# A change to a kernel

A Trainium2 kernel in raw Bass. Each change is traced through the code before it is run; then its result is given, and at the end why.

## The inputs

From the reference program:

~~~python
D_MODEL = 1024
BATCH = 1
SEQ = 2048
DEPTH = 1
DEC_BATCH = 8
DEC_SEQ = 8
PAST_LEN = 4096
PAGE_SIZE = 128
HEAD_DIM = 64
N_HEADS = D_MODEL // HEAD_DIM
SWA_HEADS = N_HEADS // 2
GDN_HEADS = N_HEADS - SWA_HEADS
SWA_KV_HEADS = 2
GQA_GROUP = SWA_HEADS // SWA_KV_HEADS
WINDOW = 128
ATTN_SCALE = HEAD_DIM ** -0.5
GDN_DK = HEAD_DIM
GDN_DV = HEAD_DIM
CONV_W = 4
GDN_CHUNK = 64
N_GROUPS = 8
EXPERTS_PER_GROUP = 8
N_EXPERTS = N_GROUPS * EXPERTS_PER_GROUP
TOP_K_IN_GROUP = 2
D_EXPERT = D_MODEL // 4
MOE_BLOCK = 128
EPS = 1e-6
SWA_Q = SWA_HEADS * HEAD_DIM
SWA_KV = SWA_KV_HEADS * HEAD_DIM
GDN_QK = GDN_HEADS * GDN_DK
GDN_V = GDN_HEADS * GDN_DV
GDN_CONV_CH = 2 * GDN_QK + GDN_V
D_MIX = SWA_Q + GDN_V
IN_SPLITS = (SWA_Q,
             SWA_Q + SWA_KV,
             SWA_Q + 2 * SWA_KV,
             SWA_Q + 2 * SWA_KV + GDN_CONV_CH,
             SWA_Q + 2 * SWA_KV + GDN_CONV_CH + GDN_V,
             SWA_Q + 2 * SWA_KV + GDN_CONV_CH + GDN_V + GDN_HEADS)
~~~

## The kernel

This version passes the check below. Parts that the changes do not touch are left out, as marked.

~~~python
import math
from contextlib import ExitStack
import numpy as np
import concourse.bass as bass
from concourse import mybir
F32 = mybir.dt.float32
I32 = mybir.dt.int32
U32 = mybir.dt.uint32
ALU = mybir.AluOpType
ACT = mybir.ActivationFunctionType
AX = mybir.AxisListType.X
P = 128
D = 1024
SEQ = 2048
NT = SEQ // P
ABSENT = 1 << 20
DB, DT = 8, 8
# ... lines 18 to 20 left out
H = 8
HD = 64
KVH = 2
W = 128
# ... lines 25 to 32 left out
NR = NG + NE
# ... lines 34 to 38 left out
STEPS = [2, 4, 8, 16]
BL = 32
# ... lines 41 to 46 left out
def constants():
# ... lines 48 to 71 left out
    row = np.arange(P)
# ... lines 73 to 99 left out
ROUTE_MIX = ROUTE["live"].stop
ROUTE_ALL = ROUTE["place0"].stop
class Chain:
    def __init__(self, eng, sem):
        self.eng, self.sem, self.base, self.n = eng, sem, 0, 0
# ... lines 105 to 114 left out
    def sb(self, name, shape, dt=F32):
        return self.enter_context(self.nc.sbuf_tensor(self.prefix + name, shape, dt))
# ... lines 117 to 148 left out
    def __init__(self, sem, n=1, short=None):
        self.sem, self.n = sem, n
        self.short = n if short is None else short
    def after(self, eng, t, k=None):
        if t >= 0:
            here = self.short if t == SAMPLES else self.n
            lost = self.n - self.short if t > SAMPLES else 0
            eng.wait_ge(self.sem, self.n * t - lost + (here if k is None else min(k, here)))
def project_in(nc, A, S):
    WK, WC, WZ, WV = H * HD, H * HD + KVH * HD, H * HD + KVH * HD + CC, 2 * H * HD + KVH * HD + CC
    WAB = WV + KVH * HD
    ST, SN = 4, SEQ // 4
# ... lines 161 to 175 left out
    with Phase(nc, "p1_") as ctx:
        sb, sem = ctx.sb, ctx.sem
        on = Once(ctx)
        two = range(2)
        def count(name, n=1):
            return Count(sem(name), n)
        w = sb("w", [P, KC, DIN])
        gain, ident, half = sb("gain", [P, D]), sb("ident", [P, P]), sb("half", [P, 2 * H])
# ... lines 184 to 209 left out
        sums = sb("sums", [P, SN])
# ... lines 211 to 226 left out
        ps = ctx.psum([P, 8, 512])
# ... lines 228 to 260 left out
        def _(sp):
            def load_x(t):
                if t >= 4:
                    turned.after(sp, t - 4 if t < 6 else t - 2)
                sp.dma_start(x_at(t)[0:n_rows(t)], rows(xp, t) if t < NT else xs).then_inc(
# ... lines 266 to 268 left out
            sp.dma_start(half[:], A["c_half"]).then_inc(on["consts_in"], 16)
            sp.dma_start(gain[:], A["norm_mix"].to_broadcast([P, D])).then_inc(on["consts_in"], 16)
            sp.dma_start(ident[:], A["c_ident"]).then_inc(on["consts_in"], 16)
# ... lines 272 to 287 left out
            sp.dma_start(log_rate[:], A["gdn_A_log"].to_broadcast([P, H])).then_inc(on["gates_in"], 16)
            sp.dma_start(shift[:], A["gdn_dt_bias"].to_broadcast([P, H])).then_inc(on["gates_in"], 16)
# ... lines 290 to 300 left out
            def store_samples():
                sp.wait_ge(on["us_ready"], 5)
                for g in range(6):
                    r = slice(g % 2 * NS, g % 2 * NS + NS)
                    for lo, hi, name, to in PIECES:
                        a, b = max(lo, 512 * g), min(hi, 512 * (g + 1))
                        if a < b:
                            src = us[r, g // 2, a - 512 * g:b - 512 * g]
                            c = slice(to + a - lo, to + b - lo)
                            dst = conv_s[:, CW - 1:, c] if name == "conv" else rows(S[name], NT, NS)[:, c]
                            sp.dma_start(dst, src).then_inc(on["us_out"], 16)
                ab_at = WAB - 512 * 5
                sp.dma_start(ab[0:NS, NT, :], us[NS:P, 2, ab_at:ab_at + 2 * H]).then_inc(on["ab_in"], 16)
# ... lines 314 to 327 left out
            def root_chain(s, step):
                if step == 0:
                    sums_kept.after(sp, s)
                    for g in range(4):
                        sp.dma_start(S["sums"][s, g], sums[32 * g:32 * g + 4]).then_inc(on["sums_out"], 16)
# ... lines 333 to 415 left out
            for b in two:
                sp.wait_ge(win_out[b], 16 * sum(3 if m == 4 else 1 for s in range(ST) for m in range(5)
                                                if win_users(s, m) % 2 == b))
                sp.wait_ge(z_out[b], 16 * NT // 2)
                sp.wait_ge(v_out[b], 16 * NT // 2)
# ... lines 421 to 423 left out
        def _(pool):
# ... lines 425 to 428 left out
            def root(t):
# ... lines 430 to 435 left out
                nc.gpsimd.tensor_tensor(rstd[b][0:r], ms[b][0:r], half[0:r, 0:1], ALU.pow).then_inc(rooted.sem, 1)
            for t in range(4):
                root(t)
            def sample_roots():
# ... lines 440 to 442 left out
                nc.gpsimd.tensor_tensor(s_root, s_root, half[0:NS], ALU.pow).then_inc(on["s_root_own"], 1)
# ... lines 444 to 460 left out
        def _(act):
# ... lines 462 to 502 left out
            def back(s, k):
# ... lines 504 to 544 left out
            for s in range(ST):
                for n in range(NJ + 1):
# ... lines 547 to 584 left out
                    if n == KEEP_AT:
                        sums_done.after(act, 2 * s + 1)
                        act.wait_ge(on["sums_out"], 64 * s)
                        nc.scalar.copy(sums[:], ps[:, 6, :]).then_inc(sums_kept.sem, 1)
# ... lines 589 to 593 left out
            nc.scalar.activation(log_rate[:], log_rate[:], ACT.Exp).then_inc(on["rate_ready"], 1)
            act.wait_ge(on["abs_ready"], 1)
            nc.scalar.activation(eg, eg, ACT.Exp, scale=-1.0).then_inc(on["exps_ready"], 1)
            act.wait_ge(on["exps_ready"], 1)
            nc.scalar.activation(eg, eg, ACT.Ln, bias=1.0).then_inc(on["log_ready"], 1)
            act.wait_ge(on["soft_ready"], 1)
            nc.scalar.activation(gb[:, :, H:2 * H], eg[:, :, H:], ACT.Exp, scale=-1.0).then_inc(on["gb_ready"], 1)
        @block.vector
        def _(dve):
# ... lines 603 to 612 left out
            def convolve(s, i, c, job):
                q = 12 * s + i
                src = ext[q % 3]
# ... lines 616 to 643 left out
            def back(s, k):
# ... lines 645 to 666 left out
            def sample_conv():
# ... lines 668 to 670 left out
                part = s_tmp.rearrange("p c (b t) -> p c b t", b=DB)
                nc.vector.tensor_tensor(out, s_ext[:, :, :, 0:DT], taps[0], ALU.mult).then_inc(on["s_taps"], 1)
                for k in range(1, CW):
                    nc.vector.tensor_tensor(part, s_ext[:, :, :, k:k + DT], taps[k], ALU.mult).then_inc(on["s_taps"], 1)
# ... lines 675 to 684 left out
            def sample_wide():
                dve.wait_ge(on["s_rooted"], 1)
                for u in (1, 0):
                    nc.vector.tensor_copy(s_wide[u], bc(s_root[:, u * H:(u + 1) * H], [NS, H, HD], 2)).then_inc(on["s_widened"], 1)
# ... lines 689 to 755 left out
        def _(pe):
# ... lines 757 to 791 left out
            def back(s, k):
# ... lines 793 to 869 left out
            tr(ps[:, 6, 0:CW * CC // P], taps_in, ident[0:CW * CC // P, 0:CW * CC // P]).then_inc(on["taps_turned"], 1)
# ... lines 871 to 916 left out
class Signal:
    def __init__(self, sem, n, ahead=1):
        self.sem, self.n, self.ahead = sem, n, ahead
    def back(self, i, d):
# ... lines 921 to 923 left out
    def part(self, i, k):
# ... lines 925 to 927 left out
def bc(ap, shape, axis):
    return ap.unsqueeze(axis).to_broadcast(shape)
# ... lines 930 to 940 left out
        self.sums, self.tops = sums[:, 0:n], cut(tops, 0, (n, NG + 1))
# ... lines 942 to 947 left out
        self.both = cut(both, 0, (n + 1, NE))
        self.bias, self.route = bias, route
    def const(self, name):
        return self.route[:, ROUTE[name]]
class Pick:
# ... lines 953 to 955 left out
        own, red, tt, c = self.own, self.red, self.eng.tensor_tensor, self.c
# ... lines 957 to 962 left out
    def shift(self, lg, shifted):
        tt, c = self.eng.tensor_tensor, self.c
        lg9 = lg.rearrange("p n (g e) -> p n g e", e=EPG)
        self.red(c.tops, lg9, ALU.max)
        tt(c.ex, lg9, bc(c.tops, [P, c.n, NG + 1, EPG], 3), ALU.subtract).then_inc(shifted, 1)
    def pick_group(self):
        own, red, tt, c = self.own, self.red, self.eng.tensor_tensor, self.c
# ... lines 970 to 977 left out
        own, red, tt, c = self.own, self.red, self.eng.tensor_tensor, self.c
# ... lines 979 to 989 left out
        own, tt, c = self.own, self.eng.tensor_tensor, self.c
# ... lines 991 to 994 left out
        own, tt, c = self.own, self.eng.tensor_tensor, self.c
# ... lines 996 to 1002 left out
        own, red, tt, c = self.own, self.red, self.eng.tensor_tensor, self.c
# ... lines 1004 to 1013 left out
    both = c.both.rearrange("p t e -> p (t e)")
    mm(out[:, 0:(n + 1) * NE], upto[:], both, start=True, stop=False)
    for d in range(1, n + 1):
        ins = mm(out[:, d * NE:(n + 1) * NE], ones[:], both[:, 0:(n + 1 - d) * NE], start=False, stop=(d == n))
    return ins
def mix_prompt(nc, A, S, O, K):
    GH, KV = H * HD, KVH * HD
    NL = len(STEPS)
    NQ, SI = NT + 1, SAMPLES
    with Phase(nc, "p3_") as ctx:
        sb, sem = ctx.sb, ctx.sem
        on = Once(ctx)
        two = range(2)
        def count(name, n=1, short=None):
            return Count(sem(name), n, short)
# ... lines 1029 to 1033 left out
        ident = K["ident"]
        upto, after, ones = (sb(n, [P, P]) for n in ("upto", "after", "ones"))
        blocks = sb("blocks", [P, NL + 2, BL])
        band, band0 = sb("band", [P, 2 * W]), sb("band0", [P, 2 * W])
# ... lines 1038 to 1043 stand in the diff
        aq = [sb(f"aq{b}", [P, 4, P]) for b in two]
        ak = [sb(f"ak{b}", [P, 2, 2 * W]) for b in two]
        av = [sb(f"av{b}", [P, 2, KVH * HD]) for b in two]
# ... lines 1047 to 1049 left out
        gt, dec = sb("gt", [P, H, P]), sb("dec", [P, H, P])
        lt = [sb(f"lt{b}", [P, H, P]) for b in two]
        qkt = [sb(f"qkt{b}", [P, H, P]) for b in two]
        inv, turned, yc = (sb(n, [P, H, BL]) for n in ("inv", "turned", "yc"))
# ... lines 1054 to 1069 left out
        s_upto, s_after, own_seq = (sb(n, [P, k]) for n, k in (("s_upto", P), ("s_after", P), ("own_seq", DB)))
# ... lines 1071 to 1080 left out
        e_all = oo[:].rearrange("p h d -> p (h d)")[:, 0:NT * H].rearrange("p (t h) -> p t h", t=NT)
# ... lines 1082 to 1084 left out
        bias, route = keys_flat[:, 6 * NE:6 * NE + NR], keys_flat[:, 6 * NE + NR:6 * NE + NR + ROUTE_MIX]
        choices = [Choice(hi - lo, vc_flat[:, 0:360], vc_flat[:, 360:365], vc_flat[:, 365:410], vc_flat[:, 410:425],
                          vc_flat[:, 425:585], vc_flat[:, 585:745], kct_flat[:, 0:640], kct_flat[:, 640:1024], bias, route)
# ... lines 1088 to 1094 left out
            return lg[:, t % 10, :]
        s_prod = oo[:].rearrange("p h d -> p (h d)").rearrange("p (c m t) -> p c m t", c=2, m=4)
        ps = ctx.psum([P, 8, 512], "ps")
# ... lines 1098 to 1104 stand in the diff
        p_ready, pn_ready = count("p_ready"), count("pn_ready", 2)
        pt_act, pt_vec, state_own = count("pt_act", 2, 1), count("pt_vec", 2, 1), count("state_own", 1, 0)
        mixt_act, hsq_ready, hnt_act, lg_ready = (count(n) for n in ("mixt_act", "hsq_ready", "hnt_act", "lg_ready"))
        r_ready, r2_ready, qs_read, o_ready, state_ready, oss_ready, mix_ready = (count(n) for n in (
            "r_ready", "r2_ready", "qs_read", "o_ready", "state_ready", "oss_ready", "mix_ready"))
        lt_ready, qk_read, qkt_ready, zs_ready = (count(n) for n in ("lt_ready", "qk_read", "qkt_ready", "zs_ready"))
        yc_ready, inv_ready, turned_ready = count("yc_ready", NL, 2), count("inv_ready", NL + 1, 3), count(
# ... lines 1112 to 1118 stand in the diff
            "proj_done", 2)
# ... lines 1120 to 1127 stand in the diff
                 (gain_o[HD:P], A["gdn_norm_w"].rearrange("o (d u) -> (o d) u", u=1))]
        WEIGHTS = [(w_out[v * HD:(v + 1) * HD, 2 * a:2 * a + 2],
                    w_window[v * GH // 2:(v + 1) * GH // 2].rearrange("(j a d) n -> a d j n", a=2, d=HD)[a])
                   for v in two for a in two]
        WEIGHTS += [(w_out[:, 4:8], w_delta.rearrange("(c p) n -> p c n", p=P)),
                    (gain, A["norm_ffn"].to_broadcast([P, D])),
                    (w_route[:, :, 0:NG], A["w_router_group"][0].rearrange("(c p) n -> p c n", p=P)),
                    (w_route[:, :, NG:], A["w_router_expert"][0].rearrange("(c p) n -> p c n", p=P))]
        FIRST_IN, SECOND_IN, THIRD_IN, WEIGHTS_IN = (16 * len(x) for x in (FIRST, SECOND, THIRD, WEIGHTS))
        SMALL_S = [(s_upto, A["c_s_upto"]), (s_after, A["c_s_after"]), (own_seq, A["c_s_own"]),
# ... lines 1138 to 1142 left out
        SAMPLES_IN = 16 * len(SMALL_S)
# ... lines 1144 to 1153 left out
        def data(t):
            return NT if t == SI else t if t < SI else t - 1
# ... lines 1156 to 1159 left out
        def block_of(b):
            return slice(b * BL, b * BL + BL)
        def half_of(k):
            return slice((k % 2) * HD, (k % 2) * HD + HD)
# ... lines 1164 to 1167 left out
        def _(sp):
            def load(dst, src, sem):
                sp.dma_start(dst if isinstance(dst, bass.AP) else dst[:], src).then_inc(sem, 16)
# ... lines 1171 to 1199 left out
            def load_x(t):
# ... lines 1201 to 1203 left out
                else:
                    load(x, rows(A["x_prompt"][0], data(t)), x_in.sem)
# ... lines 1206 to 1219 left out
            for dst, src in COPIES:
                sp.dma_start(dst, src).then_inc(on["copied"], 16)
# ... lines 1222 to 1249 left out
        def _(pool):
            nc.gpsimd.memset(state[:], 0.0).then_inc(on["cleared"], 1)
            for b in two:
# ... lines 1253 to 1263 stand in the diff
                pool.wait_ge(on["e_ready"], 2)
                kdv_done.after(pool, t - 2)
                if t == SI:
                    pool.wait_ge(on["s_exps"], 1)
                left = es[:, H:] if t == SI else e_left[:, data(t), :]
                nc.gpsimd.tensor_tensor(kd[b][:], kv[b][:, 0], bc(left, [P, H, HD], 2), ALU.mult
                                        ).then_inc(kd_ready.sem, 1)
            def own_gates():
                pool.wait_ge(on["samples_in"], SAMPLES_IN)
                nc.gpsimd.tensor_tensor(g_own[:], bc(gates[0:NS, NT, 0:H], [NS, DB, H], 1), bc(own_seq[0:NS], [NS, DB, H], 2),
# ... lines 1274 to 1288 left out
            def output_roots(t):
# ... lines 1290 to 1292 left out
                nc.gpsimd.tensor_tensor(r8[:], ms8[:], half[:, 0:H], ALU.pow).then_inc(r8_ready.sem, 1)
            def layer_root(t):
# ... lines 1295 to 1297 left out
                nc.gpsimd.tensor_tensor(hr[:], hms[:], half[:, 0:1], ALU.pow).then_inc(hr_ready.sem, 1)
# ... lines 1299 to 1301 left out
            def red(out, src, op):
                size, tt = src.shape[-1], nc.gpsimd.tensor_tensor
                while size > 2:
# ... lines 1305 to 1312 left out
                    src = half_at
# ... lines 1314 to 1336 left out
            def send_rows(g, first, last):
# ... lines 1338 to 1340 left out
                for n in range(first, last):
                    t, k = n // 2, n % 2
                    r, at = n_rows(lo + t), ROUTE["rowid"].start + 2 * (lo + t) + k
                    pool.wait_ge(K["ids_out"], 16 * (2 * lo + n))
# ... lines 1345 to 1359 stand in the diff
                if t in SEND_AT:
                    send_rows(*SEND_AT[t])
# ... lines 1362 to 1369 left out
        @block.scalar
        def _(act):
# ... lines 1372 to 1384 stand in the diff
                    return
                yc_done.after(act, t)
                x_done.after(act, t, NL)
                nc.scalar.copy(yc[:].rearrange("p h e -> p (h e)"), ps[:, 0, 0:H * BL]).then_inc(far_ready.sem, 1)
            def spread_inverse(t):
# ... lines 1390 to 1392 left out
                for q in two:
                    even, odd = block_of(2 * q), block_of(2 * q + 1)
                    nc.scalar.copy(invt[b][even, :, 0:BL], turned[even])
                    nc.scalar.copy(invt[b][odd, :, BL:], turned[odd])
# ... lines 1397 to 1404 left out
            def probabilities(t):
                nmax_ready.after(act, t)
                if t == SI:
                    for n in range(4):
                        nc.scalar.activation(s_s[:, n, :], s_s[:, n, :], ACT.Exp, bias=nm8[:, n:n + 1], accum_out=sum8[:, n:n + 1])
                    nc.scalar.activation(sm8[:, 0:4], sm8[:, 0:4], ACT.Exp).then_inc(p_ready.sem, 1)
# ... lines 1411 to 1414 left out
                nc.scalar.activation(sm8[:], sm8[:], ACT.Exp).then_inc(p_ready.sem, 1)
# ... lines 1416 to 1461 left out
            def layer_square(t):
                h_ready.after(act, t)
                r = n_rows(t)
                act.dma_start(rows(S["h"], data(t), r), h[0:r]).then_inc(h_out.sem, 16)
# ... lines 1466 to 1469 left out
            def turned_hn(t):
                hn_ready.after(act, t)
                r = n_rows(t)
                act.dma_start(rows(S["hn"], data(t), r), hn[0:r].rearrange("p c q -> p (c q)")).then_inc(hn_out.sem, 16)
# ... lines 1474 to 1495 left out
            def exponents(g):
                act.wait_ge(on["shifted"], g + 1)
                nc.scalar.activation(choices[g].ex, choices[g].ex, ACT.Exp).then_inc(on["exps"], 1)
# ... lines 1499 to 1505 left out
            for dst, src in FIRST:
                act.dma_start(dst[:], src).then_inc(on["first_in"], 16)
            for dst, src in SECOND:
                act.dma_start(dst[:], src).then_inc(on["second_in"], 16)
            act.wait_ge(on["gates_done"], 1)
            flat = "p t h -> p (t h)"
            sums = ps[:, 0, 0:3 * NT * H].rearrange("p (n c) -> p n c", n=3)
            nc.scalar.activation(e_up[:].rearrange(flat), sums[:, 0], ACT.Exp).then_inc(on["e_ready"], 1)
            act.wait_ge(on["left_ready"], 1)
            nc.scalar.activation(e_left[:], e_left[:], ACT.Exp).then_inc(on["e_ready"], 1)
            nc.scalar.activation(e_all[:].rearrange(flat), sums[:, 2], ACT.Exp).then_inc(on["e_all_ready"], 1)
            act.wait_ge(on["e_all_ready"], 1)
            e_tot = e_all[:].rearrange("p t (m a) -> p a t m", a=2)
# ... lines 1519 to 1527 stand in the diff
                if t == SI:
                    sample_products()
                if back:
# ... lines 1531 to 1560 left out
        def _(dve):
# ... lines 1562 to 1565 left out
            def lower(t):
                b = t % 2
                kkqk_done.after(dve, t)
                dec_ready.after(dve, t)
                lv_done.after(dve, t - 2)
                for hf in two:
# ... lines 1572 to 1577 stand in the diff
                tt(odd_even(qkt[b][:]), kkqk[:, :, :, 1, :], odd_even(dec[:]), ALU.mult).then_inc(qk_read.sem, 1)
            def causal(t):
                b = t % 2
                qk_read.after(dve, t)
                if t == SI:
                    dve.wait_ge(on["samples_in"], SAMPLES_IN)
                tt(qkt[b][:], qkt[b][:], bc((s_upto if t == SI else upto)[:], [P, H, P], 1), ALU.mult).then_inc(qkt_ready.sem, 1)
            def small(bank):
                return ps[:, bank, 0:H * BL].rearrange("p (h e) -> p h e", h=H)
# ... lines 1587 to 1590 left out
            def first_inverse(t):
# ... lines 1592 to 1595 left out
                tt(inv[:], small(0), bc(blocks[:, 0, :], [P, H, BL], 1), ALU.mult).then_inc(on["pair_own"], 1)
                dve.wait_ge(on["pair_own"], t + 1)
                tt(inv[:], inv[:], bc(blocks[:, NL + 1, :], [P, H, BL], 1), ALU.add).then_inc(inv_ready.sem, 1)
                turn(t, 1)
            def level_products(t, n):
# ... lines 1601 to 1603 left out
                tt(yc[:], small(0), bc(blocks[:, n + 1, :], [P, H, BL], 1), ALU.mult).then_inc(yc_ready.sem, 1)
            def level_update(t, n):
# ... lines 1606 to 1608 left out
                tt(inv[:], inv[:], small(1), ALU.subtract).then_inc(inv_ready.sem, 1)
                turn(t, n + 2)
            def sample_terms():
# ... lines 1612 to 1621 left out
                tt(r[0:NS], kv[b][0:NS, 1], r[0:NS], ALU.subtract).then_inc(r_ready.sem, 1)
# ... lines 1623 to 1631 left out
            def state_terms(t):
# ... lines 1633 to 1644 left out
                tt(r[:], kv[b][:, 1], r[:], ALU.subtract).then_inc(r_ready.sem, 1)
                tt(state[:], state[:], bc(gtot[:, data(t), :], [P, H // 2, HD], 2), ALU.mult).then_inc(state_own.sem, 1)
# ... lines 1647 to 1668 left out
            def output_norm(t):
                b = t % 2
                r8_ready.after(dve, t)
                tt(o[:], o[:], bc(r8[:], [P, H, HD], 2), ALU.mult).then_inc(on["norm_own"], 1)
# ... lines 1673 to 1676 left out
            def mask(t, g):
# ... lines 1678 to 1682 left out
                if t == SI:
                    if g == 0:
                        dve.wait_ge(on["samples_in"], SAMPLES_IN)
# ... lines 1686 to 1688 left out
                stt(s[:, 4 * g:4 * g + 4, :], banks.rearrange("p a (j k) -> p (a j) k", j=2), ATT,
                    bc((band if t else band0)[:], [P, 4, 2 * W], 1), ALU.mult, ALU.add).then_inc(masked.sem, 1)
            def maxima(t):
# ... lines 1692 to 1709 left out
                tt(sm8[:], sinks[:], m8[:], ALU.subtract).then_inc(nmax_ready.sem, 1)
# ... lines 1711 to 1729 left out
            def window_output(t):
                pv_done.after(dve, t)
                proj_done.after(dve, t - 1)
                if t == SI:
# ... lines 1734 to 1737 left out
                    ins.then_inc(swa_mixed.sem, 1)
                    return
                nc.vector.tensor_copy(mixt[:, 0:4, :], ps[:, 7, :].rearrange("p (m t) -> p m t", m=4)
                                      ).then_inc(swa_mixed.sem, 1)
            def layer_sum(t, n):
# ... lines 1743 to 1747 left out
                tt(h[:, cols], ps[:, 7 - n, :], x[:, cols], ALU.add).then_inc(h_ready.sem, 1)
# ... lines 1749 to 1775 left out
            def count_experts(g):
# ... lines 1777 to 1779 left out
                if lo <= SI < hi:
                    own(nc.vector.tensor_scalar(c.both[:, SI - lo, :], c.both[:, SI - lo, :], c.const("live"), None, ALU.mult))
                nc.vector.memset(c.both[:, c.n, :], 0.0).then_inc(on["both_ready"], 1)
            dve.wait_ge(on["gates_in"], 16)
# ... lines 1784 to 1793 stand in the diff
            for n in range(NL):
                level_products(0, n)
# ... lines 1796 to 1802 left out
            for t in range(NQ):
                front, back = t + 1 < NQ, t > 0
                state_terms(t)
                mask(t, 0)
                if front:
                    lower(t + 1)
                mask(t, 1)
# ... lines 1810 to 1817 left out
                    level_products(t + 1, 0)
                if back:
# ... lines 1820 to 1825 stand in the diff
                    picks[EXPERTS_AT[t]].pick_first()
                if front:
# ... lines 1828 to 1877 left out
            turned_hn(NQ - 1)
        @block.tensor
# ... lines 1880 to 1893 stand in the diff
                             kq[b][half_of(k), k // 2].rearrange("p c t -> p (c t)"), start=True, stop=True)
                ins.then_inc(kkqk_done.sem, 1)
            def diagonal_blocks(t):
                qk_read.after(pe, t)
                lt_ready.after(pe, t)
                for k in range(H):
                    for b in range(4):
                        ins = mm(ps[block_of(b), 0, k * BL:(k + 1) * BL], lt[t % 2][block_of(b), k, block_of(b)],
                                 blocks[block_of(b), NL + 1, :], start=True, stop=True)
# ... lines 1903 to 1941 left out
            def state_products(t):
# ... lines 1943 to 1948 left out
                if t == SI:
                    pe.wait_ge(on["samples_in"], SAMPLES_IN)
# ... lines 1951 to 1962 left out
                ins.then_inc(qs_done.sem, 1)
            def turn_products():
# ... lines 1965 to 1968 left out
                ins.then_inc(qs_done.sem, 1)
# ... lines 1970 to 1980 left out
            def new_values(t, part):
# ... lines 1982 to 1999 left out
                ins.then_inc((v1_done, lv_done, v_done)[part].sem, 1)
            def state_and_output(t):
# ... lines 2002 to 2004 left out
                for k in range(0 if t == SI else H):
                    ins = mm(ps[half_of(k), 5, (k // 2) * HD:(k // 2 + 1) * HD], kd[b][:, k, :], vn[:, k, :],
# ... lines 2007 to 2011 left out
                qkt_ready.after(pe, t)
# ... lines 2013 to 2015 left out
            def scores(t, g):
                b = t % 2
# ... lines 2018 to 2024 stand in the diff
                if t == SI:
                    flat = aq[b][:].rearrange("p m t -> p (m t)")
                    for d in range(4 * g, 4 * g + 4):
                        for v in two:
                            row, at = 64 * (d % 2) + 32 * v, d // 2 % 2 * (W + NS)
                            mm(ps[row:row + 32, 6 + g, at:at + W], flat[half_of(v), 32 * d:32 * d + 32], kct[half_of(v), d, :],
                               start=True, stop=True)
                            ins = mm(ps[row:row + 32, 6 + g, at + W:at + W + NS], flat[half_of(v), 32 * d:32 * d + 32],
                                     ak[b][half_of(v), 0, 0:NS], start=True, stop=True)
                    ins.then_inc(scored.sem, 1)
                    return
                for j in two:
                    for a in two:
                        ins = mm(ps[:, (4 if g else 6) + a, j * 256:(j + 1) * 256], aq[b][half_of(a), 2 * g + j, :],
                                 ak[b][half_of(a), 0 if g == a else 1, :], start=True, stop=True)
                ins.then_inc(scored.sem, 1)
# ... lines 2041 to 2097 left out
            def project(t, n, part):
# ... lines 2099 to 2104 left out
                for c in range(4 * part, 4 * part + 4):
                    ins = mm(ps[:, 7 - n, :], mixt[:, c, :], w_out[:, c, n * 512:(n + 1) * 512],
                             start=(c == 0), stop=(c == KC - 1))
                if part:
                    ins.then_inc(proj_done.sem, 1)
            def turn_hn(t):
                hn_ready.after(pe, t)
                for a in two:
                    for c in range(4):
                        ins = tr(ps[:, 4 + a, c * P:(c + 1) * P], hn[:, 4 * a + c, :], ident[:])
                    ins.then_inc(hnt_turned.sem, 1)
            def logits(t):
# ... lines 2117 to 2124 stand in the diff
                    pe.wait_ge(on["g_own_ready"], 1)
                    mm(ps[:, 7, P:P + H], s_upto[:], gates[:, NT, 0:H], start=True, stop=True)
                    mm(ps[:, 7, P + H:P + 2 * H], s_after[:], gates[:, NT, 0:H], start=True, stop=False)
                    mm(ps[:, 7, P + H:P + 2 * H], ident[:], gates[:, NT, 2 * H:], start=False, stop=True)
                    ins = mm(ps[:, 7, 2 * P:2 * P + DB * H], ones[0:NS, :], g_own[:].rearrange("p b h -> p (b h)"),
                             start=True, stop=True)
                if t in COUNT_AT:
                    pe.wait_ge(on["both_ready"], COUNT_AT[t] + 1)
                    ins = earlier(mm, ps[:, 7, P:], choices[COUNT_AT[t]], upto, ones)
                ins.then_inc(lg_done.sem, 1)
            pe.wait_ge(on["first_in"], FIRST_IN)
            pe.wait_ge(on["gates_in"], 16)
            for n, m in enumerate((upto, after, ones)):
# ... lines 2138 to 2154 stand in the diff
                front, back = t + 1 < NQ, t > 0
                state_products(t)
                scores(t, 0)
# ... lines 2158 to 2162 left out
                if back:
# ... lines 2164 to 2167 left out
                if back:
                    project(t - 1, 0, 0)
                new_values(t, 0)
                if back:
                    project(t - 1, 0, 1)
                if front:
                    diagonal_blocks(t + 1)
                new_values(t, 1)
# ... lines 2176 to 2181 stand in the diff
                    level_update(t + 1, 0)
                state_and_output(t)
                if front:
# ... lines 2185 to 2195 left out
                if back:
# ... lines 2197 to 2201 left out
                window_output(t)
                if front:
# ... lines 2204 to 2214 stand in the diff
                    turn_hn(t - 1)
                if front:
                    far_products(t + 1)
                if back and front:
# ... lines 2219 to 2221 left out
            h_ready.after(pe, NQ - 2)
            lg_ready.after(pe, NQ - 3)
            turn_mix(NQ - 1)
            for part in two:
                project(NQ - 1, 0, part)
# ... lines 2227 to 2241 left out
def moe(nc, A, S, O, K):
# ... lines 2243 to 2250 left out
    with Phase(nc, "p5_") as ctx:
        sb, sem = ctx.sb, ctx.sem
        on = Once(ctx)
# ... lines 2254 to 2259 left out
        two = range(2)
# ... lines 2261 to 2288 left out
        ident, w = K["ident"], K["w"]
        work = h_all[:].rearrange("p t d -> p (t d)")
        upto, ones, route = work[:, 6 * D:6 * D + P], work[:, 6 * D + P:6 * D + 2 * P], work[:, 7 * D:7 * D + ROUTE_ALL]
        bias = work[:, 8 * D:8 * D + NR]
# ... lines 2293 to 2320 left out
        half = sb("half", [P, 2 * H])
        ss, ms, rs = ([sb(f"{n}{c}", [P, 1]) for c in kept] for n in ("ss", "ms", "rs"))
        ps = ctx.psum([P, 8, 512])
# ... lines 2324 to 2343 left out
        def _(sp):
            for sig in signals:
                sp.sem_inc(sig.sem, sig.n * sig.ahead)
            sp.dma_start(bias[:, 0:NG], A["b_router_group"].to_broadcast([P, NG])).then_inc(on["bias_in"], 16)
# ... lines 2348 to 2351 left out
            sp.dma_start(upto, A["c_upto"]).then_inc(on["sums_in"], 16)
            sp.dma_start(ones, A["c_ones"]).then_inc(on["sums_in"], 16)
            sp.dma_start(lists, S["ids"][0:NE * PLACES].rearrange("(e b) c -> e b c", e=NE)[:, 0, :]).then_inc(on["lists_in"], 16)
            sp.dma_start(half[:], A["c_half"]).then_inc(on["tail_in"], 16)
            def load_weights(j, e, b):
                sp.wait_ge(gu_done.sem, gu_done.back(j, R))
                for t, (src, arrived) in enumerate(((wg, gate_in), (wu, up_in))):
                    sp.dma_start(w_gu[b][:, t].rearrange("p c f -> p (c f)"),
                                 src[bass.ds(e, 1)].rearrange("o (p c) f -> p (o c f)", p=P)).then_inc(arrived[b], 16)
                sp.wait_ge(down_done.sem, down_done.back(j, R))
# ... lines 2362 to 2379 left out
            with sp.Fori(NE - R, total, R) as i:
                for b in ring:
                    e = sp.value_load(owner[0:1, bass.ds(2 * (i + (b + R - NE)), 1)], min_val=0, max_val=NE - 1)
                    q = sp.value_load(owner[0:1, bass.ds(2 * (i + (b + 2 * R - NE)) + 1, 1)], min_val=0, max_val=NE * PLACES)
                    sp.wait_ge(homes_own.sem, homes_own.back(i + (b + R - NE), R))
# ... lines 2385 to 2391 left out
            sp.dma_start(h_all[:, early:NT, :], S["h"][early * P:SEQ].rearrange("(n p) d -> p n d", p=P)).then_inc(on["h_in"], 16)
            sp.dma_start(h_all[0:NS, NT, :], S["h"][SEQ:NTOK]).then_inc(on["h_in"], 16)
# ... lines 2394 to 2402 left out
            sp.dma_start(gain, A["norm_final"].unsqueeze(0).to_broadcast([P, D])).then_inc(on["tail_in"], 16)
            for t in range(2, CB):
                fetch(t)
            def store(t):
                sp.wait_ge(on["out_ready"], t + 1)
                sp.dma_start(rows(yp, t) if t < NT else ys, out[t % OB][0:n_rows(t)]).then_inc(stored[t % OB], 16)
# ... lines 2409 to 2416 left out
        def _(pool):
            def gather(j, b):
                pool.wait_ge(xt_ready.sem, xt_ready.back(j, R))
# ... lines 2420 to 2430 left out
            def gather_listed(j, b, arrived):
                ts, tt = nc.gpsimd.tensor_scalar, nc.gpsimd.tensor_tensor
                pool.wait_ge(xt_ready.sem, xt_ready.back(j, R))
                pool.wait_ge(raw_in[b], arrived)
                apart(pool, on["slots_ready"], 1)
                def step(k):
                    pool.wait_ge(step_own.sem, step_own.part(j + (-NE), k))
# ... lines 2438 to 2444 left out
                tt(none_f[:], none_f[:], spare[:, 1:2].to_broadcast([P, 4]), ALU.mult).then_inc(step_own.sem, 1)
# ... lines 2446 to 2449 left out
                tt(none_f[:], none_f[:], spare[:, 2:3].to_broadcast([P, 4]), ALU.add).then_inc(step_own.sem, 1)
# ... lines 2451 to 2509 left out
            def root(t):
# ... lines 2511 to 2514 left out
                nc.gpsimd.tensor_tensor(rs[c][0:r], ms[c][0:r], half[0:r, 0:1], ALU.pow).then_inc(on["rs_ready"], 1)
# ... lines 2516 to 2519 left out
        def _(act):
            act.wait_ge(on["shifted"], 1)
            nc.scalar.activation(last.ex, last.ex, ACT.Exp).then_inc(on["exps"], 1)
            def gate(j, b):
                act.wait_ge(gu_done.sem, gu_done.all(j))
                act.wait_ge(mid_ready.sem, mid_ready.back(j, 2))
# ... lines 2526 to 2530 left out
            def blocks(i, first=0):
# ... lines 2532 to 2551 left out
            def weights(t):
# ... lines 2553 to 2555 left out
                for k in range(2):
                    nc.scalar.activation(diag[t % 2][k], ident[:], ACT.Copy, scale=w[:, n, k:k + 1]).then_inc(on["diag_ready"], 1)
# ... lines 2558 to 2571 left out
        def _(dve):
# ... lines 2573 to 2641 left out
            def turn_x(j, b, bx, x_count):
                dve.wait_ge(x_in[bx], x_count)
                dve.wait_ge(gu_done.sem, gu_done.back(j, 2))
                nc.vector.transpose(xt[b].rearrange("p c (g r) -> p g c r", g=4), x[bx].rearrange("p (g a c) -> p g c a", g=4, c=KC)
                                    ).then_inc(xt_ready.sem, 1)
            def gate(j, b):
                dve.wait_ge(th_ready.sem, th_ready.all(j))
                dve.wait_ge(midt_ready.sem, midt_ready.back(j, 2))
# ... lines 2650 to 2654 left out
            def evacuate_y(j, b, sent):
                dve.wait_ge(down_done.sem, down_done.part(j, 1))
                dve.wait_ge(y_out[b], sent)
                nc.vector.tensor_copy(y[b][:, 0:512], ps[:, 0 if b else 5, :]).then_inc(y_vec.sem, 1)
            def turn_mid(j, b):
                dve.wait_ge(mid_ready.sem, mid_ready.all(j))
                dve.wait_ge(down_done.sem, down_done.back(j, 2))
# ... lines 2662 to 2666 left out
            def blocks(i, first=0):
# ... lines 2668 to 2707 left out
        def _(pe):
# ... lines 2709 to 2712 left out
            earlier(mm, ps[:, 3, :], last, upto, ones).then_inc(on["counted"], 1)
# ... lines 2714 to 2725 left out
            def gate_up(j, b, bw, arrived):
                pe.wait_ge(xt_ready.sem, xt_ready.all(j))
                pe.wait_ge(mid_ready.sem, mid_ready.back(j, 2))
# ... lines 2729 to 2733 left out
            def down(j, b, bw, arrived):
                pe.wait_ge(midt_ready.sem, midt_ready.all(j))
                pe.wait_ge(down_in[bw], arrived)
                for n in two:
                    pe.wait_ge(y_act.sem if n else y_vec.sem, y_vec.back(j, 2))
# ... lines 2739 to 2742 left out
            def blocks(i, first=0):
# ... lines 2744 to 2792 left out
def build(nc, A, O):
    S = scratch(nc)
    project_in(nc, A, S)
    with Phase(nc, "k_") as keep:
        K = {"ident": keep.sb("ident", [P, P])}
# ... lines 2798 to 2816 left out
    arrays, A, O = {}, {}, {}
# ... lines 2818 to 2823 left out
        A[name] = nc.dram_tensor(f"in_{name}", a.shape, mybir.dt.from_np(a.dtype), kind="ExternalInput").ap()
# ... lines 2825 to 2829 left out
~~~

## The check

Each version is built for the chip and then run in the instruction-level simulator with its race detector on. The run must end, and the outputs must be finite and agree with the reference within bounds. A version can fail by a data race, a semaphore race, a deadlock, NaN or inf, wrong values, a read of memory that it has not written, or a refusal by the build. The simulator fills memory that was never written with NaN and refuses most reads of bytes that still belong to an earlier tile.

## Change 1, to the kernel above

~~~diff
--- before.py
+++ after.py
@@ -1038,6 +1038,8 @@
         half = sb("half", [P, 2 * H])
         gates = sb("gates", [P, TILES, 3 * H])
         e_up, e_left = sb("e_up", [P, NT, H]), sb("e_left", [P, NT, H])
+        g_cols, g_rows = sb("g_cols", [P, 4, NT, 2]), sb("g_rows", [P, P])
+        g_sum, g_bias = sb("g_sum", [P, NT, H]), sb("g_bias", [P, NT, H])
         gtot = sb("gtot", [P, NT, H // 2])
         kq = [sb(f"kq{b}", [P, H // 2, 2, P]) for b in two]
         kv = [sb(f"kv{b}", [P, 2, H, HD]) for b in two]
@@ -1098,7 +1100,7 @@
         kq_in, kv_in, aq_in, ak_in, av_in, z_in = ([sem(f"{n}{b}_in") for b in two] for n in (
             "kq", "kv", "aq", "ak", "av", "z"))
         x_in = count("x_in", 16)
-        gt_ready, kd_ready, r8_ready, hr_ready = (count(n) for n in ("gt_ready", "kd_ready", "r8_ready", "hr_ready"))
+        kd_ready, r8_ready, hr_ready = (count(n) for n in ("kd_ready", "r8_ready", "hr_ready"))
         dec_ready, th_ready, vn1_ready, vn_ready, osq_ready = (count(n) for n in (
             "dec_ready", "th_ready", "vn1_ready", "vn_ready", "osq_ready"))
         far_ready, invt_ready = count("far_ready", 1, 0), count("invt_ready")
@@ -1112,7 +1114,8 @@
             "turned_ready", NL + 1, 3)
         masked, nmax_ready, den_ready, swa_mixed = count("masked", 2), count("nmax_ready"), count("den_ready"), count("swa_mixed")
         h_ready, hn_ready, hnt_vec = count("h_ready", 2), count("hn_ready"), count("hnt_vec")
-        scored, dsum_done, kkqk_done, qs_done = count("scored", 2), count("dsum_done", 2), count("kkqk_done"), count("qs_done")
+        scored, dsum_done, kkqk_done, qs_done = count("scored", 2), count("dsum_done"), count("kkqk_done"), count("qs_done")
+        limited = count("limited", 1, 0)
         yc_done, x_done = count("yc_done", NL + 2, 3), count("x_done", NL + 1, 2)
         v1_done, lv_done, v_done, kdv_done, o_done = (count(n) for n in ("v1_done", "lv_done", "v_done", "kdv_done", "o_done"))
         pt_turned, pv_done, mixt_turned, proj_done = count("pt_turned", 4, 2), count("pv_done"), count("mixt_turned"), count(
@@ -1120,8 +1123,8 @@
         hnt_turned, lg_done = count("hnt_turned", 2), count("lg_done")
         h_out, hn_out = count("h_out", 16), count("hn_out", 16)
         w_window, w_delta = A["w_out"][0][0:GH], A["w_out"][0][GH:]
-        FIRST = [(upto, A["c_upto"]), (after, A["c_after"]), (ones, A["c_ones"])]
-        SECOND = [(ident, A["c_ident"]), (half, A["c_half"]), (blocks, A["c_blocks"].rearrange("p (l e) -> p l e", l=NL + 2))]
+        FIRST = [(upto, A["c_upto"]), (after, A["c_after"]), (ones, A["c_ones"]), (ident, A["c_ident"])]
+        SECOND = [(half, A["c_half"]), (blocks, A["c_blocks"].rearrange("p (l e) -> p l e", l=NL + 2))]
         THIRD = [(band0, A["c_band0"]), (band, A["c_band"]),
                  (sinks_in, A["swa_sinks"].to_broadcast([P, H])),
                  (gain_o[0:HD], A["gdn_norm_w"].rearrange("o (d u) -> (o d) u", u=1)),
@@ -1253,11 +1256,10 @@
                 nc.gpsimd.memset(invt[b][:], 0.0).then_inc(on["invt_cleared"], 1)
             pool.wait_ge(on["first_in"], FIRST_IN)
             pool.wait_ge(on["gates_in"], 16)
-            def spread_gates(t):
-                dsum_done.after(pool, t - 1)
-                mask = s_upto if t == SI else upto
-                nc.gpsimd.tensor_tensor(gt[:], bc(gates[:, data(t), 0:H], [P, H, P], 2), bc(mask[:], [P, H, P], 1), ALU.mult
-                                        ).then_inc(gt_ready.sem, 1)
+            def spread_gates():
+                pool.wait_ge(on["samples_in"], SAMPLES_IN)
+                nc.gpsimd.tensor_tensor(gt[:], bc(gates[:, NT, 0:H], [P, H, P], 2), bc(s_upto[:], [P, H, P], 1), ALU.mult
+                                        ).then_inc(on["gt_ready"], 1)
             def key_decay(t):
                 b = t % 2
                 pool.wait_ge(kv_in[b], use(t))
@@ -1345,15 +1347,14 @@
                     pool.indirect_dma_start(out=S["ids"].rearrange("r (c u) -> (r c) u", u=1),
                                             out_offset=bass.IndirectOffsetOnAxis(ap=place_i[0:r, t, k:k + 1], axis=0),
                                             in_=route[0:r, at:at + 1], in_offset=None).then_inc(K["ids_out"], 16)
-            spread_gates(0)
-            spread_gates(1)
+            nc.gpsimd.tensor_copy(g_cols[:].rearrange("p g t a -> p t g a"),
+                                  gates[:, 0:NT, 0:H].rearrange("p t (g a) -> p t g a", a=2)).then_inc(on["g_cols_ready"], 1)
             key_decay(0)
             pool.wait_ge(on["second_in"], SECOND_IN)
             for t in range(NQ):
                 if t == 1:
                     own_gates()
-                if t + 2 < NQ:
-                    spread_gates(t + 2)
+                    spread_gates()
                 if t in PLACE_AT:
                     weigh_rows(PLACE_AT[t])
                     place_rows(PLACE_AT[t])
@@ -1372,13 +1373,16 @@
             def four(bank):
                 return ps[:, bank, :].rearrange("p (h t) -> p h t", h=4)
             def pair_decays(t):
-                qkt_ready.after(act, t - 1)
-                lt_ready.after(act, t - 1)
-                for n in two:
-                    dsum_done.after(act, t, n + 1)
-                    for k in range(4):
-                        ins = nc.scalar.activation(dec[:, 4 * n + k, :], ps[:, 6 + n, k * P:(k + 1) * P], ACT.Exp,
-                                                   bias=gates[:, data(t), 2 * H + 4 * n + k:2 * H + 4 * n + k + 1])
+                if t == SI:
+                    qk_read.after(act, t - 1)
+                    lt_ready.after(act, t - 1)
+                    dsum_done.after(act, t)
+                    src, bias = ps[:, 2:4, :].rearrange("p a (h t) -> p (a h) t", h=4), gates[:, NT, 2 * H:]
+                else:
+                    limited.after(act, t)
+                    src, bias = dec, g_bias[:, data(t), :]
+                for k in range(H):
+                    ins = nc.scalar.activation(dec[:, k, :], src[:, k, :], ACT.Exp, bias=bias[:, k:k + 1])
                 ins.then_inc(dec_ready.sem, 1)
             def far_copy(t):
                 if t == SI:
@@ -1519,9 +1523,9 @@
             nc.scalar.copy(gtot[0:HD], e_tot[0:HD, 0])
             nc.scalar.copy(gtot[HD:P], e_tot[HD:P, 1]).then_inc(on["e_ready"], 1)
             pair_decays(0)
+            pair_decays(1)
             act.wait_ge(on["invt_cleared"], 2)
             far_copy(0)
-            pair_decays(1)
             spread_inverse(0)
             for t in range(NQ):
                 front, back = t + 1 < NQ, t > 0
@@ -1572,6 +1576,12 @@
                     ins = tt(odd_even(lt[b][:])[:, :, 2 * hf:2 * hf + 2, :],
                              kkqk[:, :, 2 * hf:2 * hf + 2, 0, :], odd_even(dec[:])[:, :, 2 * hf:2 * hf + 2, :], ALU.mult)
                 ins.then_inc(lt_ready.sem, 1)
+            def limit(t):
+                if t == SI:
+                    return
+                dsum_done.after(dve, t)
+                tt(dec[:], ps[:, 2:4, :].rearrange("p a (h t) -> p (a h) t", h=4), bc(g_sum[:, data(t), :], [P, H, P], 2), ALU.min
+                   ).then_inc(limited.sem, 1)
             def query_keys(t):
                 b = t % 2
                 o_done.after(dve, t - 2)
@@ -1784,10 +1794,18 @@
             dve.wait_ge(on["gates_done"], 1)
             tt(e_left[:], ps[:, 1, NT * H:2 * NT * H].rearrange("p (t h) -> p t h", t=NT), gates[:, 0:NT, 2 * H:], ALU.add
                ).then_inc(on["left_ready"], 1)
+            dve.wait_ge(on["g_rows_done"], 1)
+            nc.vector.tensor_copy(g_rows[:], ps[:, 4, 0:P]).then_inc(on["g_rows_ready"], 1)
+            sums = ps[:, 0, 0:NT * H].rearrange("p (t h) -> p t h", t=NT)
+            nc.vector.tensor_copy(g_sum[:], sums).then_inc(on["g_sum_ready"], 1)
+            tt(g_bias[:], gates[:, 0:NT, 2 * H:], sums, ALU.subtract).then_inc(on["g_sum_ready"], 1)
+            dve.wait_ge(on["g_sum_ready"], 2)
+            limit(0)
             dve.wait_ge(on["e_ready"], 3)
             dve.wait_ge(on["cleared"], 1)
             lower(0)
             query_keys(0)
+            limit(1)
             dve.wait_ge(on["second_in"], SECOND_IN)
             first_inverse(0)
             causal(0)
@@ -1820,6 +1838,8 @@
                     layer_sum(t - 1, 0)
                 output_gate(t)
                 denominators(t)
+                if t + 2 < NQ:
+                    limit(t + 2)
                 if t in GROUP_AT:
                     shift_logits(GROUP_AT[t])
                 if t in EXPERTS_AT:
@@ -1880,14 +1900,27 @@
         def _(pe):
             mm, tr = nc.tensor.matmul, nc.tensor.transpose
             def pair_sums(t):
-                gt_ready.after(pe, t)
-                for n in two:
-                    mm(ps[:, 6 + n, :], (s_after if t == SI else after)[:], gt[:, 4 * n:4 * n + 4, :].rearrange("p h t -> p (h t)"),
-                       start=True, stop=True).then_inc(dsum_done.sem, 1)
+                qk_read.after(pe, t - 1)
+                lt_ready.after(pe, t - 1)
+                if t == SI:
+                    pe.wait_ge(on["gt_ready"], 1)
+                    for n in two:
+                        ins = mm(ps[:, 2 + n, :], s_after[:], gt[:, 4 * n:4 * n + 4, :].rearrange("p h t -> p (h t)"),
+                                 start=True, stop=True)
+                    ins.then_inc(dsum_done.sem, 1)
+                    return
+                for a in two:
+                    for g in range(4):
+                        part, k = block_of(g), 2 * g + a
+                        row = g * BL + 2 * data(t) + a
+                        ins = mm(ps[:, 2 + k // 4, k % 4 * P:(k % 4 + 1) * P],
+                                 ident[part, row:row + 1].to_broadcast([BL, P]), g_rows[part, :], start=True, stop=True)
+                ins.then_inc(dsum_done.sem, 1)
             def key_products(t):
                 b = t % 2
                 pe.wait_ge(kq_in[b], use(t))
                 invt_ready.after(pe, t - 1)
+                (dec_ready if t == SI else limited).after(pe, t)
                 for k in range(H):
                     at = (k % 2 * 4 + k // 2) * 256
                     ins = mm(ps[:, at // 512, at % 512:at % 512 + 256], kq[b][half_of(k), k // 2, 0, :],
@@ -2018,7 +2051,6 @@
                 if g == 0:
                     pe.wait_ge(aq_in[b], use(t))
                     pe.wait_ge(ak_in[b], use(t))
-                    dec_ready.after(pe, min(t + 1, NQ - 1))
                     lg_ready.after(pe, t - 2)
                 elif t != SI:
                     qs_read.after(pe, t)
@@ -2117,8 +2149,6 @@
                 hnt_vec.after(pe, t)
                 hnt_act.after(pe, t)
                 swa_mixed.after(pe, min(t + 1, NQ - 1))
-                if t + 3 < NQ:
-                    dec_ready.after(pe, t + 3)
                 for c in range(KC):
                     ins = mm(ps[:, 7, 0:NR], hnt[:, c, :], w_route[:, c, :], start=(c == 0), stop=(c == KC - 1))
                 if t == SI - 3:
@@ -2138,17 +2168,20 @@
                 ins = mm(ps[:, n % 2, n * NT * H:(n + 1) * NT * H].rearrange("p (t h) -> p t h", t=NT), m[:],
                          gates[:, 0:NT, 0:H], start=True, stop=True)
             ins.then_inc(on["gates_done"], 1)
+            pe.wait_ge(on["g_cols_ready"], 1)
+            mm(ps[:, 4, 0:P], g_cols[:].rearrange("p g t a -> p (g t a)"), upto[:], start=True, stop=True
+               ).then_inc(on["g_rows_done"], 1)
+            pe.wait_ge(on["g_rows_ready"], 1)
+            pair_sums(0)
             pe.wait_ge(on["e_ready"], 3)
-            pair_sums(0)
             key_products(0)
             pe.wait_ge(on["second_in"], SECOND_IN)
             diagonal_blocks(0)
+            pair_sums(1)
             for n in range(NL):
                 level_products(0, n)
                 level_update(0, n)
             far_products(0)
-            dec_ready.after(pe, 0)
-            pair_sums(1)
             far_update(0)
             pe.wait_ge(on["cleared"], 1)
             for t in range(NQ):
@@ -2176,6 +2209,8 @@
                 if front:
                     level_products(t + 1, 0)
                 new_values(t, 2)
+                if t + 2 < NQ:
+                    pair_sums(t + 2)
                 if back:
                     project(t - 1, 1, 0)
                 if front:
@@ -2204,11 +2239,6 @@
                     level_products(t + 1, 3)
                 if t == SI:
                     sample_kdv(3)
-                if t + 2 < NQ:
-                    if back:
-                        h_ready.after(pe, t - 1)
-                    swa_mixed.after(pe, t)
-                    pair_sums(t + 2)
                 if front:
                     level_update(t + 1, 3)
                 if back and front:
~~~

### Trace

1. Hunks in order.
- SBUF: g_cols [P,4,16,2], g_rows [P,128], and g_sum and g_bias [P,16,8] are added.
- gt_ready leaves the counts. dsum_done now counts 1 per tile, and limited is new.
- ident moves from SECOND to FIRST.
- Pool: spread_gates serves only the sample tile, called once at t == 1. g_cols is copied from gates.
- ACT: pair_decays reads dec with g_bias, or banks 2-3 for SI. pair_decays(1) moves before far_copy(0).
- DVE: limit(t) reads banks 2-3 and writes dec. The prologue reads bank 4 and bank 0. limit(t+2) follows denominators.
- PE: pair_sums moves from banks 6-7 to 2-3, using 32-row matmuls. key_products gains a wait, while scores and logits lose dec_ready waits. The prologue writes g_rows sums to bank 4. The tail pair_sums goes, along with its h_ready and swa_mixed waits.

2. Is the layout right? g_cols flattened is column g*32 + 2t + a, holding head 2g+a. The product with `upto` puts G_i, the running gate sum of that head and tile, in row g*32+2t+a. pair_sums reads `row = g * BL + 2 * data(t) + a`. For t=0, g=0, a=0 it is 0; for t=7, g=2, a=1 it is 79, inside 64..95; for t=15, g=3, a=1 it is 127, inside 96..127. The stationary column of ident picks exactly that row, so every output partition gets G_i. Output column block k=2g+a agrees with head k. Indices close.

3. Is the formula the same? Formerly the product with `after` gave the sum over j < l <= i, which is G_i - G_j for i > j and 0 otherwise. Now it is min(G_i, G_j) plus (log term - G_j). If the gates are non-positive, as decay logs are, both agree. g_sum comes from `ps[:, 0, 0:NT * H]`, the `upto` product (n=0), which is G_j. Values close, apart from rounding.

4. Are the new operands legal? limit reads one PSUM tensor and an SBUF broadcast, and writes fp32 SBUF. Pool touches only SBUF. The stationary is [32,128] with step 0 and the moving operand [32,128], with partition starts 0/32/64/96. Nothing in the Trainium skill forbids a zero column step there. Each output is 128 fp32 columns in one bank.

5. First writes. ident is needed by pair_sums(0), and PE waits `on["first_in"], FIRST_IN` with ident counted in it. g_rows: PE waits g_cols_ready, then DVE waits g_rows_done and copies, then PE waits g_rows_ready. g_bias and g_sum: `g_sum_ready` reaches 2 before limit(0), and ACT reads g_bias only after limited. gt: gt_ready is incremented after samples_in, and `pe.wait_ge(on["gt_ready"], 1)` stands before SI's read. No unwritten read appears.

6. Does the prologue deadlock? PE: pair_sums(0), key_products(0) after limited(0), diagonal_blocks(0), then pair_sums(1) waiting for qk_read(0) and lt_ready(0). DVE: limit(0), lower(0), query_keys(0), limit(1). DVE's limit(1) needs pair_sums(1), whose waits are met by work before limit(1). ACT's pair_decays(1) needs limited(1) and comes before far_copy(0), whose products are later on PE. No cycle. In the loop, limit(t+2) needs PE after new_values(t,2), and that needs lower(t+1), issued earlier on DVE. At t=14, limit(16) returns, and key_products(16) waits on dec_ready. The left-out lines cannot be checked.

7. Is dec overwritten while still in use? limit(1) waits dsum_done(1), which PE reaches only after qk_read(0) and lt_ready(0), the last readers of dec for tile 0. The same holds for t+2. SI waits on both counts directly. This closes.

8. Who reads which PSUM bank in the prologue? The gate sums go to bank `n % 2`: n=0 at bank 0 columns 0-127, n=1 at bank 1, n=2 at bank 0 columns 256-383. ACT after gates_done reads `sums[:, 0]` (bank 0), waits left_ready, runs Exp on e_left, then reads `sums[:, 2]` (bank 0 again). DVE formerly read only bank 1 in this span. Now, after the left_ready instruction, it waits g_rows_done, copies bank 4, then issues `tensor_copy(g_sum[:], sums)` and the g_bias subtraction, both on bank 0, all 128 partitions. Is there a wait between these and ACT's bank-0 reads? DVE waits gates_done, g_rows_done and g_sum_ready. None comes from ACT; the e_ready 3 wait stands after limit(0). ACT waits left_ready, incremented before DVE's bank-0 reads, and e_all_ready of its own. So the two ACT reads and the two DVE reads share bank 0 in every quadrant with nothing ordering them. The Trainium skill's PSUM page states that two engines reading one bank and quadrant together raise a collision, ScalarE-read with VectorE-read included. This stays open as a fault.

9. What of the row tiles in pair_sums? For a=0 the inner loop issues g=0 (partitions 0-31, k=0, bank 2), g=1 (32-63, k=2, bank 2), g=2 (64-95, k=4, bank 3), g=3 (96-127, k=6, bank 3). For a=1 the same banks repeat with k=1,3,5,7. Output covers all 128 partitions. So g=0 and g=1 are different row tiles into bank 2 and the same quadrants, back to back, with no wait. The skill's tiling text says different row tiles run concurrently and cannot access one PSUM bank at the same time; queue order alone does not prevent it. Contrast key_products: `at = (k % 2 * 4 + k // 2) * 256` puts row half 0 in banks 0-1 and half 1 in banks 2-3; the prompt scores use bank `+ a`. diagonal_blocks puts each row block into its own output quadrant. The new loop has no such separation. A second bank conflict, met at pair_sums(0) and at every prompt tile.

10. Remaining bank uses. key_products(t) overwrites banks 2-3 after `limited.after(pe, t)`, or after dec_ready for SI, so the readers have finished. pair_sums(t+2) follows qk_read and lt_ready of t+1. Bank 4's columns are read before g_rows_ready.

11. Removed waits. The tail pair_sums used to hold swa_mixed(t) and h_ready(t-1) before scores(t+1,0) reused banks 6-7. For later trips turn_hn's `hn_ready` and logits' `swa_mixed` cover much of it. For t=0 neither runs, and scores(1,0) has only lg_ready(-1), which is void. The chain through level_update(1,3) and state_products(1) lies partly in left-out lines, so this stays undecided and is not counted.

12. Weighing. Arithmetic, first writes and wait order hold. Two conflicts need no unseen line: DVE and ACT reading bank 0 in the prologue, and adjacent row tiles writing bank 2 (and 3) over the same quadrants. The second occurs on every schedule; both belong to the same class. The expected outcome is a report of a PSUM bank conflict near the start of the mixing phase. The residual doubt is how strictly the detector treats read pairs and row tiles.

Verdict before the run: it fails with a data race (chance of passing: 17 in 100).

### Result

The version failed with a data race.

~~~text
PsumBankConflict: PSUM bank conflict (core 0): DVE READ(p3_ps) and the earlier Activation READ(p3_ps) both use PSUM bank 0, partitions 0-31, and nothing orders them: the earlier instruction is Activation instruction #340 and engine DVE is only synchronized with Activation instructions through #331.
Prior Instruction I-4753 : ACT Activation out=[dt.float32@p3_oo_set:[[512, 128], [1, 128]]] in=[dt.float32@p3_ps_set+256:[[4096, 128], [1, 128]], 0, 1, 0] func=ActivationFunctionType.Exp  update:S[p3_e_all_ready]++1
Current Instruction I-6012 : DVE TensorCopy out=[dt.float32@p3_g_sum_set:[[128, 128], [1, 128]]] in=[dt.float32@p3_ps_set:[[4096, 128], [1, 128]]]  update:S[p3_g_sum_ready]++1
~~~

## Trying a fix

Step 8 found it: ACT #340 is the `e_all` Exp, I-6012 the `g_sum` copy, and #331 is as far as DVE's waits reach. DVE must wait for `e_all_ready`. Step 9's row tiles get full-height operands; step 11's lost `swa_mixed` order likely matters at `scores(1, 0)`.

~~~diff
--- before.py
+++ after.py
@@ -1798,4 +1798,5 @@
             nc.vector.tensor_copy(g_rows[:], ps[:, 4, 0:P]).then_inc(on["g_rows_ready"], 1)
             sums = ps[:, 0, 0:NT * H].rearrange("p (t h) -> p t h", t=NT)
+            dve.wait_ge(on["e_all_ready"], 1)
             nc.vector.tensor_copy(g_sum[:], sums).then_inc(on["g_sum_ready"], 1)
             tt(g_bias[:], gates[:, 0:NT, 2 * H:], sums, ALU.subtract).then_inc(on["g_sum_ready"], 1)
@@ -1912,8 +1913,8 @@
                 for a in two:
                     for g in range(4):
-                        part, k = block_of(g), 2 * g + a
+                        k = 2 * g + a
                         row = g * BL + 2 * data(t) + a
                         ins = mm(ps[:, 2 + k // 4, k % 4 * P:(k % 4 + 1) * P],
-                                 ident[part, row:row + 1].to_broadcast([BL, P]), g_rows[part, :], start=True, stop=True)
+                                 ident[:, row:row + 1].to_broadcast([P, P]), g_rows[:], start=True, stop=True)
                 ins.then_inc(dsum_done.sem, 1)
             def key_products(t):
@@ -2053,4 +2054,5 @@
                     pe.wait_ge(ak_in[b], use(t))
                     lg_ready.after(pe, t - 2)
+                    swa_mixed.after(pe, t - 1)
                 elif t != SI:
                     qs_read.after(pe, t)
~~~

The `e_all` Exp is ACT's last bank 0 read there and needs only `left_ready`, which DVE has already raised, so the wait closes the race without a cycle. A full column of `ident` selects the same row of `g_rows`, all of it written. The `swa_mixed` wait stands later than the one removed. The main risk is a loop user of banks 2 and 3 in left-out lines. Chance of passing: 72 in 100.

The patched version passed the check.

The run confirms that the `e_all_ready` wait cures the reported pair; no chip run was made. It gives up the 32-row tiles of `pair_sums`; the overlap of `g_sum` with `e_all` that the wait rules out was the fault itself. "DVE must wait for `e_all_ready`" is too strong: `e_ready` at 3, moved up, would do. The `swa_mixed` wait guesses at left-out lines; neither it nor the full-height operands was tested alone.

## Why change 1 failed

The rule, from the message and the Trainium skill's PSUM page, goes by bank and quadrant, reads against reads included, so disjoint columns do not help. Before the change DVE read only bank 1 there. The page measured ScalarE-read with VectorE-read as a collision, with wrong data, so overlap in time would harm a chip; not run here. No run shows the row-tile conflict of `pair_sums`.

The trace in hindsight. Step 8 decided it, and the run stopped on the pair of engines and the bank that it names. Step 9's row-tile conflict fits the printed loop and the PSUM page, but the run stopped on the other pair, so step 12's "occurs on every schedule" stays not run. Step 6's "limit(16) returns" takes SI as 16, and the value of `SAMPLES` is not printed. The printed `else t - 1` in `data` and the `t > SAMPLES` case in `Count.after` provide for tiles after SI, which speaks against 16; the early return and the `dec_ready` wait go with SI, whichever trip that is. Step 11 rests on left-out lines. The patched version adds a `swa_mixed` wait to `scores`, and its pass does not show whether that wait was needed.

To carry over. When a change gives an engine a new read or write of a PSUM bank, list every other engine that touches the same quadrants of that bank in the same span, reads and other columns included, and find the wait that orders each pair. When a contraction is split into row blocks, check that different row tiles do not write one bank and quadrant without a wait between them.
